# A change to a kernel

A Trainium2 kernel in Tile. Each change is traced through the code before it is run; then its result is given, and at the end why.

## The inputs

From the reference program:

~~~python
D_MODEL = 1024
BATCH = 1
SEQ = 512
DEPTH = 1
DEC_BATCH = 1
DEC_SEQ = 1024
PAST_LEN = 128
HEAD_DIM = 64
N_Q_HEADS = 8
N_KV_HEADS = 2
GROUP = N_Q_HEADS // N_KV_HEADS
ATTN_W = N_Q_HEADS * HEAD_DIM
KV_W = N_KV_HEADS * HEAD_DIM
POOL_WINDOWS = (2, 4, 8, 16)
POOL_CH = 128
POOL_W = POOL_CH * len(POOL_WINDOWS)
MIX_W = ATTN_W + POOL_W
IN_W = ATTN_W + 2 * KV_W + POOL_W
D_FF = 4 * D_MODEL
PLE_DIM = 256
GRID_W = 64
ROPE_THETA = 10000.0
ROPE_PAIRS = HEAD_DIM // 4
Q_BLOCK = 128
EPS = 1e-6
kernel_name = "hybrid_gqa_pool_encoder"
_drawn_inputs = setup_inputs
def setup_inputs(seed: int = 0) -> dict:
    key = jax.random.key(seed)
    ks = jax.random.split(key, 20)
    f32 = jnp.float32
    def nrm(k, shape, scale):
        return jax.random.normal(k, shape, f32) * scale
    def gain(k, shape):
        return 1.0 + 0.05 * jax.random.normal(k, shape, f32)
    return {
        "x_prompt": nrm(ks[0], (BATCH, SEQ, D_MODEL), 1.0),
        "x_sample": nrm(ks[1], (DEC_BATCH, DEC_SEQ, D_MODEL), 1.0),
        "p_prompt": nrm(ks[2], (DEPTH, BATCH, SEQ, PLE_DIM), 1.0),
        "p_sample": nrm(ks[3], (DEPTH, DEC_BATCH, DEC_SEQ, PLE_DIM), 1.0),
        "norm_mix_g": gain(ks[4], (DEPTH, D_MODEL)),
        "w_in": nrm(ks[5], (DEPTH, D_MODEL, IN_W), D_MODEL ** -0.5),
        "q_norm_g": gain(ks[6], (DEPTH, HEAD_DIM)),
        "k_norm_g": gain(ks[7], (DEPTH, HEAD_DIM)),
        "w_pool": nrm(ks[8], (DEPTH, len(POOL_WINDOWS), POOL_CH, POOL_CH), POOL_CH ** -0.5),
        "pool_scale": gain(ks[9], (DEPTH, POOL_W)),
        "w_out": nrm(ks[10], (DEPTH, MIX_W, D_MODEL), MIX_W ** -0.5),
        "norm_mlp_g": gain(ks[11], (DEPTH, D_MODEL)),
        "w_up": nrm(ks[12], (DEPTH, D_MODEL, D_FF), D_MODEL ** -0.5),
        "w_down": nrm(ks[13], (DEPTH, D_FF, D_MODEL), D_FF ** -0.5),
        "norm_ple_g": gain(ks[14], (DEPTH, D_MODEL)),
        "w_ple_gate": nrm(ks[15], (DEPTH, D_MODEL, D_MODEL), D_MODEL ** -0.5),
        "w_ple_proj": nrm(ks[16], (DEPTH, PLE_DIM, D_MODEL), PLE_DIM ** -0.5),
        "final_norm_g": gain(ks[17], (D_MODEL,)),
    }
def setup_inputs(seed=0):
    import zlib
    import numpy as np
    out = dict(_drawn_inputs(seed))
    spreads = {}
    factors = {'q_norm_g': 8.0, 'k_norm_g': 8.0, 'norm_ple_g': 24.969}
    for name, (base, spread) in spreads.items():
        noise = np.random.default_rng([zlib.crc32(name.encode()), seed]).standard_normal(out[name].shape)
        drawn = base * np.exp(spread * noise) if base else spread * noise
        out[name] = __import__('jax').numpy.asarray(drawn.astype(out[name].dtype))
    for name, factor in factors.items():
        out[name] = (out[name] * factor).astype(out[name].dtype)
    return out
~~~

## The kernel

This version passes the check below. Parts that the changes do not touch are left out, as marked.

~~~python
import math
from collections import deque
from contextlib import ExitStack
import concourse.bass as bass
import concourse.tile as tile
from concourse import mybir
from concourse._compat import with_exitstack
F32 = mybir.dt.float32
F32R = mybir.dt.float32r
AF = mybir.ActivationFunctionType
ALU = mybir.AluOpType
AX = mybir.AxisListType
PSUM = bass.MemoryType.PSUM
DRAM = bass.MemoryType.DRAM
NOSYNC = mybir.DependencyInfo(mybir.DependencyClass.NoSync, mybir.DependencyReason.DATA)
P = 128
D = 1024
KD = D // P
EPS = 1e-6
NQ, NKV, HD = 8, 2, 64
NH = NQ + NKV
WINDOWS = (2, 4, 8, 16)
PAD = 8
SEQS = ((0, 8), (8, 4))
NT = 12
NF = 32
CH = 512
# ... lines 28 to 35 stand in the diff
    class pe:
        @staticmethod
        def matmul(*a, **k):
            last_pe[0] = nc.tensor.matmul(*a, **k).ins
        @staticmethod
        def transpose(*a, **k):
            last_pe[0] = nc.tensor.transpose(*a, **k).ins
    def load(dst, src):
        ins = sy.dma_start(dst, src).ins
        if last_pe[0] is not None:
# ... lines 46 to 51 stand in the diff
    dram = ctx.enter_context(tc.tile_pool(name="dram", bufs=1, space=DRAM))
    pst = ctx.enter_context(tc.tile_pool(name="pst", bufs=2, space=PSUM))
    eng = mybir.EngineType
    ctx.enter_context(tc.manual_schedule(engines={eng.PE, eng.Activation, eng.DVE, eng.Pool}))
    def slot(shape, dt, name):
        n = math.prod(shape[1:])
        full = slots.tile([P, SLOT], dt, tag="s", name=name)
        v = full[:, 0:n]
        if len(shape) == 3:
            v = v.rearrange("p (a b) -> p a b", a=shape[1])
        elif len(shape) == 4:
            v = v.rearrange("p (a b c) -> p a b c", a=shape[1], b=shape[2])
        return v
    def tp_ps(name):
        return pst.tile([P, CH], F32, tag="tp", name=name)
    def psum_tags(**tags):
        pool = tc.alloc_tile_pool(name="ps_" + "_".join(tags), bufs=1, space=PSUM, reuse_waits="tile")
        def get(tag, name):
            return pool.tile([P, tags[tag][0] * CH], F32, tag=tag, name=name, bufs=tags[tag][1])
        return get, pool.release
    mhalf = const.tile([P, NH], F32, name="mhalf")
    gp.memset(mhalf, -0.5)
    def rstd_of(ss, eps, name, n=1):
        r = small.tile([P, NH], F32, tag="rstd", name=name, bufs=6)
        gp.tensor_scalar(r[:, :n], ss[:, :n], eps, None, op0=ALU.add)
        gp.tensor_tensor(r[:, :n], r[:, :n], mhalf[:, :n], op=ALU.pow)
        return r
# ... lines 79 to 85 stand in the diff
        raw = slot([P, KD, P], F32, f"xt{t}")
        for part in parts:
            load(raw[:, part], xT[t][:, part])
        return raw
    def split_x(t, raw, part=slice(0, KD)):
        if part.start == 0:
            xt[t] = [slot([P, KD, P], F32R, f"x{t}_{i}") for i in range(2)]
        hi, lo = (x[:, part] for x in xt[t])
        sc.copy(hi, raw[:, part])
        ve.tensor_tensor(lo, raw[:, part], as32(hi), op=ALU.subtract)
    def load_xn(t):
        nat = slot([P, D], F32, f"xn{t}")
        load(nat, xn[t * P:(t + 1) * P, :])
        return nat
    def stat_x(t, nat):
        ss = small.tile([P, 1], F32, tag="ss", name=f"ssx{t}")
        sc.activation(nat, nat, AF.Square, scale=1.0 / math.sqrt(D), accum_out=ss)
        rx[t] = rstd_of(ss, EPS, f"rx{t}")
    rx = {}
    w2raw = {}
    gmix_sb = const.tile([P, KD], F32, name="gmix_sb")
    def load_w(k):
        raw = slot([P, D], F32, f"w1r{k}")
        load(raw, w1[k])
        if k % 2 == 0:
            w2raw[k // 2] = slot([P, 2, 256], F32, f"w2r{k}")
            load(w2raw[k // 2], w2[k // 2])
            w2t = slot([P, 2, 2, 256], F32R, f"w2_{k}")
            W2[k], W2[k + 1] = [[w2t[:, b, i] for i in range(2)] for b in range(2)]
        W1[k] = [slot([P, D], F32R, f"w1_{k}_{i}") for i in range(2)]
        return raw, w2raw[k // 2][:, k % 2]
    def split_w(k, raws):
        g = gmix_sb[:, k:k + 1]
        for r, W in zip(raws, (W1[k], W2[k])):
            sc.activation(W[0], r, AF.Copy, scale=g)
            ve.scalar_tensor_tensor(W[1], r, g, as32(W[0]), op0=ALU.mult, op1=ALU.subtract)
    load(gmix_sb, g_mix)
    head, tail = slice(0, 2), slice(2, KD)
    x0 = load_x(0, (head,))
    raws = [load_w(0)]
    load(x0[:, tail], xT[0][:, tail])
# ... lines 127 to 131 left out
    for k in range(1, KD):
        if k + 1 < KD:
            raws.append(load_w(k + 1))
        split_w(k, raws[k])
        if k == 1:
            split_x(1, x1)
    n0, n1 = load_xn(0), load_xn(1)
    x2, n2 = load_x(2), load_xn(2)
    stat_x(0, n0)
    stat_x(1, n1)
    id_sb = const.tile([P, P], F32, name="id_sb")
# ... lines 143 to 148 stand in the diff
    load(edge_sb, edge)
    csr = slot([P, 2, 8, 32], F32, "csr")
    load(csr, cs)
    tab = {}
    for nm, g in (("q", q_g), ("k", k_g)):
        graw = small.tile([P, HD], F32, tag="graw", name=f"g{nm}", bufs=2)
        load(graw, g)
        if nm == "k":
            gp.tensor_scalar(graw, graw, 8.0, None, op0=ALU.mult)
        tb = slot([P, 2, 8, HD], F32, f"tab{nm}")
        for i in range(2):
            gp.tensor_tensor(
                tb[:, i].rearrange("p a (b c) -> p a b c", b=2),
                graw.rearrange("p (b c) -> p b c", b=2).unsqueeze(1).to_broadcast([P, 8, 2, 32]),
                csr[:, i].unsqueeze(2).to_broadcast([P, 8, 2, 32]), op=ALU.mult)
            tab[nm, i] = tb[:, i]
    def transpose4(dst, src):
        for i in range(4):
            pe.transpose(dst[:, i * P:(i + 1) * P], src[:, i * P:(i + 1) * P], id_sb)
    zs = {}
    def mm_k(t, k):
        if k == 0:
            zs[t] = ps("z", f"z{t}")
        z = zs[t]
        for i, (x_, w_) in enumerate(((0, 0), (0, 1), (1, 0))):
            st, sp = (k == 0 and i == 0), (k == KD - 1 and i == 2)
            x = xt[t][x_][:, k, :]
            pe.matmul(z[:, 0:512], x, W1[k][w_][:, 0:512], start=st, stop=sp)
            pe.matmul(z[:, 512:1024], x, W1[k][w_][:, 512:1024], start=st, stop=sp)
            pe.matmul(z[:, 1024:1280], x, W2[k][w_], start=st, stop=sp)
    ks, vs, uT = {}, {}, {}
    def start_chunk(c):
        ks[c] = [slot([P, NKV, CH], F32R, f"ks{c}_{i}") for i in range(2)]
        vs[c] = slot([P, 4, NKV, P], F32R, f"vs{c}")
    def start_u(c):
        two = [slot([P, 2, CH + 2 * PAD], F32, f"uT{c}{i}") for i in range(2)]
        uT[c] = two
        for i in range(2):
            if c != 1:
                gp.memset(two[i][:, :, 0:PAD], 0.0)
            if c != 0:
                gp.memset(two[i][:, :, PAD + CH:], 0.0)
    ev = {}
    def evac(t, s):
        j = t - SEQS[s][0]
        c, b = t // 4, t % 4
        z = zs.pop(t)
        xt.pop(t)
        r = rx.pop(t)[:, 0:1]
        s1 = slot([P, D], F32, f"ea{t}")
# ... lines 199 to 209 left out
        ve.tensor_tensor(a, qz, qz, op=ALU.mult)
        hs = small.tile([P, NH], F32, tag="hs", name=f"hs{t}", bufs=2)
        ve.tensor_reduce(hs, a, axis=AX.X, op=ALU.add)
# ... lines 213 to 216 left out
        ve.tensor_tensor(qz, qz, hr.unsqueeze(2).to_broadcast([P, NH, HD]), op=ALU.mult)
        for dst, i in ((a, 0), (qz, 1)):
# ... lines 219 to 228 left out
    def turn_u(t):
# ... lines 230 to 232 left out
        up = tp_ps(f"up{t}")
# ... lines 234 to 243 left out
    def turn_qk(t):
        c, b = t // 4, t % 4
        _, qd, kd, _ = ev.pop(t)
# ... lines 247 to 253 left out
        for e in range(2):
            h0, l0 = (0, HD) if e == 0 else (HD, 0)
            sc.copy(qs[h0:h0 + HD, :, e, :], qpv[h0:h0 + HD])
            ve.tensor_tensor(qs[l0:l0 + HD, :, e, :], qpv[h0:h0 + HD], as32(qs[h0:h0 + HD, :, e, :]),
                             op=ALU.subtract)
        sy.dma_start(qs_d[t], as32(qs).rearrange("p i e t -> p (i e t)"))
        kpv = kp[:, 0:NKV * P].rearrange("p (g t) -> p g t", g=NKV)
        kh, kl = ks[c]
        sc.copy(kh[:, :, b * P:(b + 1) * P], kpv)
        ve.tensor_tensor(kl[:, :, b * P:(b + 1) * P], kpv, as32(kh[:, :, b * P:(b + 1) * P]), op=ALU.subtract)
    wpt = slot([P, 2, 4 * P], F32R, "wp")
    wp = [wpt[:, i].rearrange("p (a b) -> p a b", a=4) for i in range(2)]
    wpr = slot([P, 4, P], F32, "wpr")
    load(wpr, w_pool)
    sc.copy(wp[0], wpr)
    gp.tensor_tensor(wp[1], wpr, as32(wp[0]), op=ALU.subtract)
    def pool_window(c, g):
        w, W_ = WINDOWS[g], CH + 2 * PAD
        src = uT[c][g // 2][:, g % 2]
        ab = slot([P, 2, W_], F32, f"win{c}{g}")
        cur, oth = ab[:, 0], ab[:, 1]
        lo, hi, h = 1, W_, 1
        gp.tensor_tensor(cur[:, lo:hi], src[:, lo - 1:hi - 1], src[:, lo:hi], op=ALU.add)
        yield
        while 2 * h < w:
            lo, hi = lo + h, hi - h
            gp.tensor_tensor(oth[:, lo:hi], cur[:, lo - h:hi - h], cur[:, lo + h:hi + h], op=ALU.add)
            cur, oth, h = oth, cur, 2 * h
            yield
        for at, e, here in ((PAD, 0, c != 1), (PAD + CH - h, PAD, c != 0)):
            if here:
                gp.tensor_tensor(cur[:, at:at + h], cur[:, at:at + h], edge_sb[:, g, e:e + h], op=ALU.mult)
        dd = cur[:, PAD:PAD + CH]
        gp.tensor_scalar(dd, dd, 1.0 / w, 1.0, op0=ALU.mult, op1=ALU.mult)
        yield
        gp.tensor_tensor(dd, dd, src[:, PAD:PAD + CH], op=ALU.subtract)
        yield
        dhl = slot([P, 2, CH], F32R, f"dhl{c}{g}")
        gp.tensor_scalar(dhl[:, 0], dd, 1.0, 1.0, op0=ALU.mult, op1=ALU.mult)
        yield
        gp.tensor_tensor(dhl[:, 1], dd, as32(dhl[:, 0]), op=ALU.subtract)
        products.append((c, g, dhl))
    products, windows = [], deque()
    def pool_step():
        while windows:
            try:
                return next(windows[0])
            except StopIteration:
                windows.popleft()
                return
    def pool_product(c, g, dhl):
        py = tp_ps(f"py{c}{g}")
        for i, (w_, d_) in enumerate(three([w[:, g, :] for w in wp], [dhl[:, 0], dhl[:, 1]])):
            pe.matmul(py, w_, d_, start=i == 0, stop=i == 2)
# ... lines 308 to 324 stand in the diff
        mm_k(0, k)
        mm_k(1, k - 1)
    evac(0, 0)
    mm_k(1, KD - 1)
    evac(1, 0)
    split_x(2, x2)
    stat_x(2, n2)
    nxt = load_x(3), load_xn(3)
    rotary(0)
    for t in range(2, NT):
        if t % 4 == 0:
            start_chunk(t // 4)
        for k in range(KD):
# ... lines 338 to 345 left out
            if k == 2 and t + 1 < NT:
                split_x(t + 1, nxt[0])
                stat_x(t + 1, nxt[1])
                if t + 2 < NT:
# ... lines 350 to 354 left out
            if k == 2 and t in (5, 8):
                windows.extend(pool_window(t // 4 - 1, g) for g in range(4))
            if k == 4 and products:
                pool_product(*products.pop(0))
            if k > 1:
                pool_step()
            if t == NT - 1 and k == 5:
# ... lines 362 to 364 left out
    ps, ps_free = psum_tags(s=(2, 2), acc=(1, 2))
    fill = deque()
    WO = {}
    hT = {}
    def load_wo(k):
        WO[k] = slot([P, D], F32, f"wor{k}")
        load(WO[k], w_out[k * P:(k + 1) * P, :])
    def split_wo(k):
        raw, WO[k] = WO[k], [slot([P, D], F32R, f"wo{k}_{i}") for i in range(2)]
        sc.copy(WO[k][0], raw)
        gp.tensor_tensor(WO[k][1], raw, as32(WO[k][0]), op=ALU.subtract)
    class Unit:
# ... lines 377 to 385 left out
        def score(self, j):
            hq, nch = self.g * 4 + j, self.nc
            S = ps("s", f"S{self.id}{j}")
            for c in range(nch):
                for i in range(2):
                    pe.matmul(S[:, c * CH:(c + 1) * CH], qsb[self.t][:, hq, :], ks[self.t0 // 4 + c][i][:, self.g, :],
                              start=i == 0, stop=i == 1)
            nm = small.tile([P, 1], F32, tag="nm", name=f"nm{self.id}{j}")
            ve.tensor_reduce(nm, S[:, :nch * CH], axis=AX.X, op=ALU.max, negate=True)
            self.S[j] = S, nm
        def soften(self, j):
            S, nm = self.S.pop(j)
            for c in range(self.nc):
                if j % 2 == 0:
                    self.pr[j // 2, c] = slot([P, 2, CH], F32, f"pr{self.id}{j}{c}")
                sc.activation(self.pr[j // 2, c][:, j % 2], S[:, c * CH:(c + 1) * CH], AF.Exp, bias=nm,
                              accum_out=self.sums[:, j, c:c + 1])
        def norm(self, j):
            rr = small.tile([P, 1], F32, tag="rr", name=f"rr{self.id}{j}")
            if self.nc == 2:
                ve.tensor_tensor(rr, self.sums[:, j, 0:1], self.sums[:, j, 1:2], op=ALU.add)
                ve.reciprocal(rr, rr)
            else:
                ve.reciprocal(rr, self.sums[:, j, 0:1])
            for c in range(self.nc):
                p = self.pr[j // 2, c][:, j % 2]
                gp.tensor_scalar(p, p, rr, 1.0, op0=ALU.mult, op1=ALU.mult)
        def turn(self, kt):
            tp = tp_ps(f"tp{self.id}{kt}")
            c, b = kt // 4, kt % 4
            for j in range(4):
                pe.transpose(tp[:, j * P:(j + 1) * P], self.pr[j // 2, c][:, j % 2, b * P:(b + 1) * P], id_sb)
            self.pt[kt] = tp
        def split(self, kt):
            tp, self.pt[kt] = self.pt[kt], slot([P, 2, CH], F32R, f"pt{self.id}{kt}")
            sc.copy(self.pt[kt][:, 0], tp)
            ve.tensor_tensor(self.pt[kt][:, 1], tp, as32(self.pt[kt][:, 0]), op=ALU.subtract)
        def weigh(self, kt):
            if kt == 0:
                self.o = ps("acc", f"o{self.id}")
            v = vs[self.t0 // 4 + kt // 4][:, kt % 4, self.g, :]
            pt = self.pt.pop(kt)
# ... lines 428 to 430 left out
        def finish(self):
            g, o = self.g, self.o
            ob = slot([P, D], F32, f"ob{self.id}")
            oc = ob[:, 512:768].rearrange("p (i t) -> p i t", i=2)
            sc.copy(ob[0:HD, 0:512], o[HD:P])
            ov = o.rearrange("p (i e t) -> p i e t", i=2, e=2)
            obv = ob[:, 0:512].rearrange("p (i e t) -> p i e t", i=2, e=2)
            for e in range(2):
# ... lines 439 to 483 stand in the diff
    def load_k():
        ks[2] = [slot([P, NKV, CH], F32R, f"ksr{i}") for i in range(2)]
        for d_, x in zip(kv_d, ks[2]):
            load(flat(x), d_)
    def load_v():
        vs[2] = slot([P, 4, NKV, P], F32R, "vsr")
        load(flat(vs[2]), kv_d[2])
    def product():
        pool_product(*products.pop(0))
# ... lines 493 to 500 stand in the diff
        if j == 0:
# ... lines 502 to 511 stand in the diff
        if last:
            last[0].soften(last[1])
        fresh = turning.pop(0) if turning else []
        if cur:
            cur.score(j)
        if last:
            last[0].norm(last[1])
# ... lines 519 to 525 stand in the diff
            un_.turn(kt)
        for un_, kt in fresh:
# ... lines 528 to 581 stand in the diff
            raw = slot([P, D], F32, f"w{nm}r{f}")
            load(raw, src)
            W.append(raw)
        WM[f] = W
    def split_mlp(f):
        for i, nm in enumerate("ud"):
            raw = WM[f][i]
            hl = [slot([P, D], F32R, f"w{nm}{i}_{f}") for i in range(2)]
            sc.copy(hl[0], raw)
            gp.tensor_tensor(hl[1], raw, as32(hl[0]), op=ALU.subtract)
            WM[f][i] = hl
    def up(f, c):
        pu = tp_ps(f"pu{f}{c}")
        for k in range(KD):
            sl = slice(k * P, (k + 1) * P)
            for i, (w_, m_) in enumerate(three([w[:, sl] for w in WM[f][0]], [mt(c, 0, k), mt(c, 1, k)])):
                pe.matmul(pu, w_, m_, start=k == 0 and i == 0, stop=k == KD - 1 and i == 2)
        a = small.tile([P, CH], F32, tag="ra", name=f"ra{f}{c}", bufs=1)
        r = slot([P, 2, CH], F32R, f"r{f}{c}")
        sc.activation(a, pu, AF.Relu)
        sc.activation(r[:, 0], a, AF.Square)
        gp.tensor_tensor(a, a, a, op=ALU.mult)
        rr_[f, c] = r
# ... lines 605 to 746 stand in the diff
    x = np.concatenate([f["x_sample"][0], f["x_prompt"][0]], 0)
    p = np.concatenate([f["p_sample"][0, 0], f["p_prompt"][0, 0]], 0)
    def tiles_T(a):
        return a.reshape(NT, P, a.shape[1] // P, P).transpose(0, 3, 2, 1)
    perm = np.concatenate([np.arange(0, 16), np.arange(32, 48), np.arange(16, 32), np.arange(48, 64)])
    w = f["w_in"][0]
    cols = np.concatenate([h_ * HD + perm for h_ in range(NH)] + [np.arange(NH * HD, 1280)])
    w = w[:, cols].reshape(KD, P, 1280)
    def rows(g):
        return np.broadcast_to(g, (P, g.shape[-1]))
    pos = np.arange(1024)
    inv = np.float32(10000.0) ** (-np.arange(16, dtype=np.float32) / np.float32(16))
    ang = np.concatenate([(pos // 64).astype(np.float32)[:, None] * inv,
                          (pos % 64).astype(np.float32)[:, None] * inv], 1)
    cs = np.stack([np.cos(ang), np.sin(ang)]).astype(np.float32)
    cs = cs.reshape(2, 8, P, 32).transpose(2, 0, 1, 3)
    edge = np.ones((4, 2 * PAD), np.float32)
    for g, win in enumerate(WINDOWS):
        half = win // 2
        for i in range(half):
            edge[g, i] = np.float32(win) / np.float32(i + half)
# ... lines 768 to 781 stand in the diff
    }
def kernel(**inputs):
    import numpy as _np
    import concourse.bacc as _bacc
    import concourse.tile as _tile
    from concourse import mybir as _mybir
    from concourse.bass_utils import run_bass_kernel_spmd as _run
    nc = _bacc.Bacc("TRN2", target_bir_lowering=False, num_devices=1)
    arrays, args = {}, []
    for name, a in _layout(inputs).items():
        a = _np.ascontiguousarray(a)
        arrays[f"in_{name}_dram"] = a
        args.append(nc.dram_tensor(f"in_{name}_dram", a.shape, _mybir.dt.from_np(a.dtype), kind="ExternalInput").ap())
    for i, (shape, dtype) in enumerate(_OUTS):
        dt = _mybir.dt.from_np(_np.dtype(dtype))
        args.append(nc.dram_tensor(f"out_{i}_dram", shape, dt, kind="ExternalOutput").ap())
# ... lines 798 to 801 stand in the diff
~~~

## The check

Each version is built for the chip and then run in the instruction-level simulator with its race detector on. The run must end, and the outputs must be finite and agree with the reference within bounds. A version can fail by a data race, a semaphore race, a deadlock, NaN or inf, wrong values, a read of memory that it has not written, or a refusal by the build. The simulator fills memory that was never written with NaN and refuses most reads of bytes that still belong to an earlier tile. Tile gives a tile its slot at its first write; tiles of one tag take their slots in the order in which the code first writes them, while other ready work may be reordered; a deadlock over slots is found when the kernel is built.

## Change 1, to the kernel above

~~~diff
--- before.py
+++ after.py
@@ -28,8 +28,8 @@
 SLOT = 2 * (CH + 2 * PAD)
 NSLOT = 49
 @with_exitstack
-def encoder_layer(ctx, tc, xT, xn, pT, w1, w2, w_pool, w_out, w_up, w_down, w_gate, w_proj,
-                  g_mix, g_ple, g_mlp, g_fin, q_g, k_g, p_scale, cs, edge, ident, y_prompt, y_sample):
+def encoder_layer(ctx, tc, xT, xn, xr, pT, w1, w2, w_pool, w_out, w_up, w_down, w_gate, w_proj,
+                  g_mix, g_ple, g_mlp, g_fin, q_g, k_g, p_scale, cs, edge, ident, y_out):
     nc = tc.nc
     last_pe = [None]
     ve, sc, gp, sy = nc.vector, nc.scalar, nc.gpsimd, nc.sync
@@ -46,6 +46,8 @@
             tc.add_manual_dep(ins, last_pe[0].name, NOSYNC, reason="not before its turn")
     def as32(ap):
         return ap.bitcast(F32)
+    def flat(ap):
+        return as32(ap).rearrange("p a b -> p (a b)" if len(ap.shape) == 3 else "p a b c -> p (a b c)")
     const = ctx.enter_context(tc.tile_pool(name="const", bufs=1))
     small = ctx.enter_context(tc.tile_pool(name="small", bufs=4))
     slots = ctx.enter_context(tc.tile_pool(name="slots", bufs=NSLOT))
@@ -79,7 +81,7 @@
     def three(a, b):
         return ((a[0], b[0]), (a[0], b[1]), (a[1], b[0]))
     qs_d = [dram.tile([P, NQ * P], F32, name=f"qs_d{t}") for t in range(NT)]
-    yT_d = [[dram.tile([P, 4, CH], F32, name=f"yT_d{c}_{i}") for i in range(2)] for c in range(3)]
+    yT_d = [[dram.tile([P, D], F32, name=f"yT_d{c}_{g}") for g in range(4)] for c in range(3)]
     ps, ps_free = psum_tags(z=(3, 2))
     xt, W1, W2 = {}, {}, {}
     def load_x(t, parts=(slice(0, KD),)):
@@ -143,6 +145,15 @@
     load(id_sb, ident)
     gple_sb = const.tile([P, KD], F32, name="gple_sb")
     load(gple_sb, g_ple)
+    gmlp_sb = const.tile([P, KD], F32, name="gmlp_sb")
+    load(gmlp_sb, g_mlp)
+    gfin_sb = const.tile([P, KD], F32, name="gfin_sb")
+    load(gfin_sb, g_fin)
+    mean_sb = const.tile([P, 1], F32, name="mean_sb")
+    gp.memset(mean_sb, 1.0 / D)
+    ones_sb = const.tile([P, P], F32R, name="ones_sb")
+    gp.memset(as32(ones_sb), 1.0)
+    gp.tensor_scalar(ones_sb, as32(ones_sb), 1.0, 1.0, op0=ALU.mult, op1=ALU.mult)
     psc_sb = const.tile([P, 4], F32, name="psc_sb")
     load(psc_sb, p_scale)
     edge_sb = const.tile([P, 4, 2 * PAD], F32, name="edge_sb")
@@ -308,17 +319,11 @@
         y = slot([P, 2, CH], F32R, f"y{c}{g}")
         sc.activation(y[:, 0], py, AF.Copy, scale=psc_sb[:, g:g + 1])
         ve.scalar_tensor_tensor(y[:, 1], py, psc_sb[:, g:g + 1], as32(y[:, 0]), op0=ALU.mult, op1=ALU.subtract)
-        for i in range(2):
-            sy.dma_start(yT_d[c][i][:, g, :], as32(y[:, i]))
-    cat, qsb = {}, {}
+        sy.dma_start(yT_d[c][g], flat(y))
+    qsb = {}
     def load_q(t):
         qsb[t] = slot([P, NQ, P], F32R, f"qb{t}")
         load(as32(qsb[t]).rearrange("p h t -> p (h t)"), qs_d[t])
-    def load_cat(t):
-        cat[t] = [slot([P, KD, P], F32R, f"cat{t}_{i}") for i in range(2)]
-        b = t % 4
-        for i in range(2):
-            load(as32(cat[t][i][:, 4:8, :]), yT_d[t // 4][i][:, :, b * P:(b + 1) * P])
     start_chunk(0)
     mm_k(0, 0)
     for k in range(1, KD):
@@ -439,45 +444,98 @@
                 ve.tensor_tensor(oc[e * HD:(e + 1) * HD], ov[0:HD, :, e, :], obv[0:HD, :, e, :], op=ALU.add)
             self.oc = oc
         def join(self):
-            g, oc = self.g, self.oc
-            ch, cl = (x[:, 2 * g:2 * g + 2, :] for x in cat[self.t])
+            g, oc, (p, b) = self.g, self.oc, divmod(self.t, 2)
+            if p not in cat:
+                cat[p] = [slot([P, 4, 2 * P], F32R, f"cat{p}_{i}") for i in range(2)]
+            ch, cl = (x[:, 2 * g:2 * g + 2, b * P:(b + 1) * P] for x in cat[p])
             sc.copy(ch, oc)
             gp.tensor_tensor(cl, oc, as32(ch), op=ALU.subtract)
-            if g == NKV - 1:
-                fill.extend(out_proj(self.t))
-    rm, later = {}, []
-    def stat_h(t, nm):
-        junk = slot([P, D], F32, f"jk{nm}{t}")
-        ss = small.tile([P, 1], F32, tag="ss", name=f"ss{nm}{t}")
-        sc.activation(junk, hT[t], AF.Square, scale=1.0 / math.sqrt(D), accum_out=ss)
-        r = small.tile([P, 1], F32, tag="r" + nm, name=f"r{nm}{t}", bufs=NT)
-        gp.tensor_scalar(r, ss, EPS, None, op0=ALU.add)
-        gp.tensor_tensor(r, r, mhalf[:, 0:1], op=ALU.pow)
-        return r
-    def out_proj(t):
+            if g == NKV - 1 and b == 1:
+                fill.extend(heads_out(p))
+    cat, yb = {}, {}
+    chores = deque()
+    def step(n=1):
+        while n and chores:
+            try:
+                next(chores[0])
+                n -= 1
+            except StopIteration:
+                chores.popleft()
+    def rsqrt_rows(parts, w, dst, name):
+        n = w // P
+        ss = tp_ps(f"ss{name}")
+        for b in range(n):
+            for i, part in enumerate(parts):
+                pe.matmul(ss[:, b:b + 1], part[:, b * P:(b + 1) * P], mean_sb, start=i == 0, stop=i == len(parts) - 1)
+        r = small.tile([P, 4], F32, tag="rs", name=f"rs{name}", bufs=2)
+        ve.tensor_scalar(r[:, :n], ss[:, :n], EPS, None, op0=ALU.add)
+        gp.tensor_tensor(r[:, :n], r[:, :n], mhalf[:, :n], op=ALU.pow)
+        rh = small.tile([P, 2, 4], F32R, tag="rh", name=f"rh{name}", bufs=2)
+        gp.tensor_scalar(rh[:, 0, :n], r[:, :n], 1.0, 1.0, op0=ALU.mult, op1=ALU.mult)
+        gp.tensor_tensor(rh[:, 1, :n], r[:, :n], as32(rh[:, 0, :n]), op=ALU.subtract)
+        dg = slot([P, 2, w], F32R, f"dg{name}")
+        for i, e in ((0, gp), (1, ve)):
+            e.tensor_tensor(dg[:, i].rearrange("p (a b) -> p a b", a=n), id_sb.unsqueeze(1).to_broadcast([P, n, P]),
+                            as32(rh[:, i, :n]).unsqueeze(2).to_broadcast([P, n, P]), op=ALU.mult)
+        yield
+        bc = tp_ps(f"bc{name}")
+        for i in range(2):
+            pe.matmul(bc[:, :w], ones_sb, dg[:, i], start=i == 0, stop=i == 1)
+        sc.copy(dst, bc[:, :w])
+        yield
+    bcs = {}
+    def stat(c, nm):
+        acc = slot([P, 2, CH], F32, f"sq{nm}{c}")
+        sc.activation(acc, hT[c][0], AF.Square)
+        yield
+        for a in range(1, 4):
+            sq = slot([P, 2, CH], F32, f"sq{nm}{c}{a}")
+            sc.activation(sq, hT[c][a], AF.Square)
+            ve.tensor_tensor(acc, acc, sq, op=ALU.add)
+            yield
+        bcs[nm, c] = acc[:, 1]
+        yield from rsqrt_rows([acc[:, 0], acc[:, 1]], CH, acc[:, 1], f"{nm}{c}")
+    def load_pool(c):
+        yb[c] = [slot([P, 2, CH], F32R, f"yb{c}{g}") for g in range(4)]
+        for g in range(4):
+            load(flat(yb[c][g]), yT_d[c][g])
+    def load_h(c, a):
+        hT.setdefault(c, {})[a] = slot([P, 2, CH], F32, f"h{c}{a}")
+        load(hT[c][a], xr[c, a])
+    def pool_out(c):
         st = {}
-        def piece(half, q):
+        def piece(d, q):
             def go():
-                sl = slice(half * CH, (half + 1) * CH)
-                if half == 0 and q == 0:
-                    hT[t] = slot([P, D], F32, f"h{t}")
-                    load(hT[t], xn[t * P:(t + 1) * P, :])
+                h = hT[c][d // 2][:, d % 2]
                 if q == 0:
-                    st[half] = ps("acc", f"po{t}{half}")
-                for k in ((4, 5), (6, 7), (0, 1), (2, 3))[q]:
-                    for i, (x_, w_) in enumerate(three([c[:, k, :] for c in cat[t]], [w[:, sl] for w in WO[k]])):
-                        pe.matmul(st[half], x_, w_, start=k == 4 and i == 0, stop=k == 3 and i == 2)
-                if q == 3:
-                    ve.tensor_tensor(hT[t][:, sl], st[half], hT[t][:, sl], op=ALU.add)
-                    if half == 1:
-                        later.append(lambda: rm.__setitem__(t, stat_h(t, "m")))
+                    st[d] = ps("acc", f"pp{c}{d}")
+                    if d % 2 == 0 and d < KD - 2:
+                        load_h(c, d // 2 + 1)
+                for g in (2 * q, 2 * q + 1):
+                    ws = [w[:, d * P:(d + 1) * P] for w in WO[4 + g]]
+                    for i, (w_, y_) in enumerate(three(ws, [yb[c][g][:, 0], yb[c][g][:, 1]])):
+                        pe.matmul(st[d], w_, y_, start=g == 0 and i == 0, stop=g == 3 and i == 2)
+                if q == 1:
+                    ve.tensor_tensor(h, st[d], h, op=ALU.add)
             return go
-        return [piece(half, q) for half in range(2) for q in range(4)]
+        return [piece(d, q) for d in range(KD) for q in range(2)]
+    def heads_out(p):
+        c, sl = p // 2, slice(p % 2 * 2 * P, (p % 2 + 1) * 2 * P)
+        def piece(d):
+            def go():
+                h = hT[c][d // 2][:, d % 2, sl]
+                po = ps("acc", f"po{p}{d}")[:, 0:2 * P]
+                for k in range(4):
+                    ws = [w[:, d * P:(d + 1) * P] for w in WO[k]]
+                    for i, (w_, x_) in enumerate(three(ws, [x[:, k, :] for x in cat[p]])):
+                        pe.matmul(po, w_, x_, start=k == 0 and i == 0, stop=k == 3 and i == 2)
+                ve.tensor_tensor(h, po, h, op=ALU.add)
+                if d == KD - 1 and p % 2:
+                    chores.append(stat(c, "m"))
+            return go
+        return [piece(d) for d in range(KD)]
     units = [(s, t, g) for s in range(2) for t in range(SEQS[s][0], sum(SEQS[s])) for g in range(NKV)]
-    load_cat(0)
     kv_d = [dram.tile([P, D], F32, name=f"kv_d{i}") for i in range(3)]
-    def flat(ap):
-        return as32(ap).rearrange("p a b -> p (a b)" if len(ap.shape) == 3 else "p a b c -> p (a b c)")
     def store_kv():
         for d_, x in zip(kv_d, (*ks.pop(2), vs.pop(2))):
             sy.dma_start(d_, flat(x))
@@ -493,8 +551,21 @@
     first_prompt = 4 * NKV * SEQS[0][1]
     extras = {1: (lambda: turn_u(NT - 1),), 3: (lambda: rotary(NT - 1),), 8: (lambda: turn_qk(NT - 1), store_kv),
               first_prompt - 2: (load_k,), first_prompt: (load_v,)}
-    wo_order = (4, 5, 6, 7, 0, 1, 2, 3)
+    for k in range(4, 8):
+        load_wo(k)
+    load_pool(0)
+    load_h(0, 0)
+    def also(*acts):
+        return lambda: [act() for act in acts]
+    wo_in = [also(lambda: [load_wo(k) for k in range(4)])] + [lambda k=k: split_wo(k) for k in range(4)]
+    wo_back = [also(lambda: [load_wo(k) for k in range(4, 8)], lambda: load_pool(2), lambda: load_h(2, 0))]
+    wo_back += [lambda k=k: split_wo(k) for k in range(4, 8)]
+    pool1 = pool_out(1)
+    pool0 = pool_out(0)
+    pool0[12] = also(pool0[12], lambda: load_pool(1), lambda: load_h(1, 0))
+    fill.extend(pool0 + pool1 + wo_in)
     windows.extend(pool_window(2, g) for g in range(4))
+    WO_BACK, WO_SPLIT = 68, {0: 4, 1: 5, 2: 6, 3: 7}
     turning, lag, last, done = [], [], None, []
     for at in range(4 * len(units) + 6):
         idx, j = divmod(at, 4)
@@ -502,10 +573,9 @@
             cur = Unit(*units[idx]) if idx < len(units) else None
             if cur and cur.g == 0 and cur.t + 1 < NT:
                 load_q(cur.t + 1)
-        if cur and cur.g == 0 and j == 2:
-            load_cat(cur.t)
-        if at < 16 and at % 2 == 0:
-            load_wo(wo_order[at // 2])
+        if at == WO_BACK:
+            fill.extend(wo_back)
+            fill.extend(pool_out(2))
         for un_ in done:
             un_.finish()
         joining = done
@@ -519,7 +589,7 @@
             if last[1] == 3:
                 n = last[0].n
                 turning += [[(last[0], kt) for kt in range(i * n // 4, (i + 1) * n // 4)] for i in range(4)]
-        filled = bool(fill)
+        filled = bool(fill) and at >= 4
         if filled:
             done = [un_ for un_, kt in lag if un_.weigh(kt)]
         for un_, kt in fresh:
@@ -528,54 +598,40 @@
             un_.split(kt)
         for un_ in joining:
             un_.join()
-        for go in later:
-            go()
-        later.clear()
         if not filled:
             done = [un_ for un_, kt in lag if un_.weigh(kt)]
-        for _ in range(1 if cur else 2):
-            if fill:
-                fill.popleft()()
+        if at >= 4:
+            for _ in range(1 if cur else 2):
+                if fill:
+                    fill.popleft()()
         lag = fresh
         last = (cur, j) if cur else None
         for go in extras.get(at, ()):
             go()
-        if 2 <= at < 18 and at % 2 == 0:
-            split_wo(wo_order[at // 2 - 1])
+        if at in WO_SPLIT:
+            split_wo(WO_SPLIT[at])
         if at > 3:
             if products:
                 pool_product(*products.pop(0))
             pool_step()
+            step()
     for un_ in done:
         un_.finish()
         un_.join()
-    mT, WM, rr_, ms = {}, {}, {}, {}
-    gm = slot([P, D], F32, "gm")
-    load(gm, g_mlp)
+    mT, WM, rr_ = {}, {}, {}
     def mt(c, i, k):
         return mT[c, i, k // 2][:, k % 2, :]
-    def prep_m(t, on_pool=False):
-        m = ms[t] = slot([P, D], F32, f"mn{t}")
-        if on_pool:
-            gp.tensor_scalar(m, hT[t], rm[t], 1.0, op0=ALU.mult, op1=ALU.mult)
-            gp.tensor_tensor(m, m, gm, op=ALU.mult)
-        else:
-            ve.scalar_tensor_tensor(m, hT[t], rm[t], gm, op0=ALU.mult, op1=ALU.mult)
-    def prep_turn(t):
-        c, b = t // 4, t % 4
-        if b == 0:
+    def prep(c):
+        for a in range(4):
+            m = slot([P, 2, CH], F32, f"mn{c}{a}")
+            for e in range(2):
+                ve.scalar_tensor_tensor(m[:, e], hT[c][a][:, e], gmlp_sb[:, 2 * a + e:2 * a + e + 1], bcs["m", c],
+                                        op0=ALU.mult, op1=ALU.mult)
             for i in range(2):
-                for a in range(4):
-                    mT[c, i, a] = slot([P, 2, CH], F32R, f"m{c}_{i}_{a}")
-        m = ms.pop(t)
-        for q in range(2):
-            tp = tp_ps(f"mt{t}{q}")
-            transpose4(tp, m[:, q * CH:(q + 1) * CH])
-            tpv = tp.rearrange("p (a k t) -> p a k t", a=2, k=2)
-            for a in range(2):
-                hi, lo = (mT[c, i, 2 * q + a][:, :, b * P:(b + 1) * P] for i in range(2))
-                sc.copy(hi, tpv[:, a])
-                ve.tensor_tensor(lo, tpv[:, a], as32(hi), op=ALU.subtract)
+                mT[c, i, a] = slot([P, 2, CH], F32R, f"m{c}_{i}_{a}")
+            sc.copy(mT[c, 0, a], m)
+            gp.tensor_tensor(mT[c, 1, a], m, as32(mT[c, 0, a]), op=ALU.subtract)
+            yield
     def load_mlp(f):
         W = []
         for nm, src in (("u", w_up[f]), ("d", w_down[f * P:(f + 1) * P, :])):
@@ -605,142 +661,166 @@
         low.append(lambda: ve.tensor_tensor(r[:, 1], a, as32(r[:, 0]), op=ALU.subtract))
     def down(f, c):
         r = rr_.pop((f, c))
-        for b in range(4):
-            t = c * 4 + b
-            pd = ps("d", f"pd{f}{t}")
-            bs = slice(b * P, (b + 1) * P)
-            for i, (x_, w_) in enumerate(three([r[:, 0, bs], r[:, 1, bs]], WM[f][1])):
-                for half in range(2):
-                    sl = slice(half * CH, (half + 1) * CH)
-                    pe.matmul(pd[:, sl], x_, w_[:, sl], start=i == 0, stop=i == 2)
-            ve.tensor_tensor(hT[t], pd, hT[t], op=ALU.add)
-            if b == 1 and low:
+        for a in range(4):
+            pd = ps("d", f"pd{f}{c}{a}")
+            for e in range(2):
+                d = 2 * a + e
+                ws = [w[:, d * P:(d + 1) * P] for w in WM[f][1]]
+                for i, (w_, x_) in enumerate(three(ws, [r[:, 0], r[:, 1]])):
+                    pe.matmul(pd[:, e * CH:(e + 1) * CH], w_, x_, start=i == 0, stop=i == 2)
+            ve.tensor_tensor(hT[c][a], pd.rearrange("p (a b) -> p a b", a=2), hT[c][a], op=ALU.add)
+            if a == 1 and low:
                 low.popleft()()
     low = deque()
-    EARLY = 5
-    for i in range(100):
-        if not fill and i >= 3 * EARLY:
-            break
-        if i % 3 == 0 and i // 3 < EARLY:
-            prep_m(i // 3)
-        if i % 3 == 2 and i // 3 < EARLY:
-            prep_turn(i // 3)
-        if i == 4:
-            load_mlp(0)
-        if i == 9:
+    load_mlp(0)
+    chores.append(prep(0))
+    at = 0
+    while fill:
+        fill.popleft()()
+        step()
+        if at == 3:
             split_mlp(0)
-        if i == 10:
+        if at == 4:
             load_mlp(1)
-        for go in later:
-            go()
-        later.clear()
-        if fill:
-            fill.popleft()()
-    for go in later:
-        go()
+        at += 1
     ps_free()
     ps, ps_free = psum_tags(d=(2, 3))
     split_mlp(1)
-    turns = deque(range(EARLY, NT))
-    prep_m(EARLY, True)
-    def prep_next():
-        if turns:
-            t = turns.popleft()
-            if t + 1 < NT:
-                prep_m(t + 1, True)
-            prep_turn(t)
+    chores.extend(prep(c) for c in (1, 2))
+    while (0, 1, 3) not in mT:
+        step()
     for c in range(3):
-        for step in (up, down):
+        while (c, 1, 3) not in mT:
+            step()
+        for what in (up, down):
             for f in range(2):
-                step(f, c)
+                what(f, c)
                 if low:
                     low.popleft()()
-                prep_next()
+                step(3)
         if c == 1:
             load_mlp(2)
     split_mlp(2)
+    WG, WP, gin = {}, {}, {}
+    def load_g(k):
+        WG[k] = slot([P, D], F32, f"wgr{k}")
+        load(WG[k], w_gate[k * P:(k + 1) * P, :])
+    def split_g(k):
+        raw, WG[k] = WG[k], [slot([P, D], F32R, f"wg{k}_{i}") for i in range(2)]
+        g = gple_sb[:, k:k + 1]
+        sc.activation(WG[k][0], raw, AF.Copy, scale=g)
+        ve.scalar_tensor_tensor(WG[k][1], raw, g, as32(WG[k][0]), op0=ALU.mult, op1=ALU.subtract)
+    def load_p(k):
+        WP[k] = slot([P, D], F32, f"wpr{k}")
+        load(WP[k], w_proj[k * P:(k + 1) * P, :])
+    def split_p(k):
+        raw, WP[k] = WP[k], [slot([P, D], F32R, f"wpj{k}_{i}") for i in range(2)]
+        sc.copy(WP[k][0], raw)
+        gp.tensor_tensor(WP[k][1], raw, as32(WP[k][0]), op=ALU.subtract)
+    def gate_in(c):
+        raw = slot([P, 2, CH], F32, f"pr{c}")
+        load(raw, pT[c])
+        hl = gin[c, "h"] = []
+        for a in range(4):
+            hl.append([slot([P, 2, CH], F32R, f"hg{c}{a}_{i}") for i in range(2)])
+            sc.copy(hl[a][0], hT[c][a])
+            gp.tensor_tensor(hl[a][1], hT[c][a], as32(hl[a][0]), op=ALU.subtract)
+            yield
+        pp = gin[c, "p"] = [slot([P, 2, CH], F32R, f"pp{c}_{i}") for i in range(2)]
+        sc.copy(pp[0], raw)
+        gp.tensor_tensor(pp[1], raw, as32(pp[0]), op=ALU.subtract)
+        yield
+        yield from stat(c, "g")
     order = [(f, c) for f in range(2, NF) for c in range(3)]
     for i, (f, c) in enumerate(order):
         up(f, c)
-        if c == 0 and f + 1 < NF:
-            load_mlp(f + 1)
-        elif c == 1 and f + 1 < NF:
-            split_mlp(f + 1)
+        if f + 1 < NF:
+            if c == 0:
+                load_mlp(f + 1)
+            elif c == 1:
+                split_mlp(f + 1)
+        elif c == 0:
+            load_p(0), load_p(1), load_g(0), load_g(1)
+        elif c == 1:
+            load_g(2), load_g(3), load_g(4), load_g(5)
+        else:
+            load_g(6), load_g(7)
+            step(2)
         if i:
             down(*order[i - 1])
         elif low:
             low.popleft()()
+        if f == NF - 1:
+            if c == 0:
+                split_p(0), split_p(1), split_g(0), split_g(1)
+            elif c == 1:
+                split_g(2), split_g(3), split_g(4), split_g(5)
+                chores.append(gate_in(0))
+            else:
+                split_g(6), split_g(7)
+                step(3)
     down(*order[-1])
     ps_free()
     ps, ps_free = psum_tags(g=(1, 6))
-    WG, WP = [], []
-    for k in range(KD):
-        raw = slot([P, D], F32, f"wgr{k}")
-        load(raw, w_gate[k * P:(k + 1) * P, :])
-        WG.append([slot([P, D], F32R, f"wg{k}_{i}") for i in range(2)])
-        g = gple_sb[:, k:k + 1]
-        sc.activation(WG[k][0], raw, AF.Copy, scale=g)
-        ve.scalar_tensor_tensor(WG[k][1], raw, g, as32(WG[k][0]), op0=ALU.mult, op1=ALU.subtract)
-    for k in range(2):
-        raw = slot([P, D], F32, f"wpr{k}")
-        load(raw, w_proj[k * P:(k + 1) * P, :])
-        WP.append([slot([P, D], F32R, f"wpj{k}_{i}") for i in range(2)])
-        sc.copy(WP[k][0], raw)
-        gp.tensor_tensor(WP[k][1], raw, as32(WP[k][0]), op=ALU.subtract)
-    gf = slot([P, D], F32, "gf")
-    load(gf, g_fin)
-    gt = {}
-    def gate_in(t):
-        pp = slot([P, 4, 2, P], F32R, f"pp{t}")
-        raw = slot([P, 2, P], F32, f"pr{t}")
-        load(raw, pT[t])
-        sc.copy(pp[:, 0], raw)
-        gp.tensor_tensor(pp[:, 1], raw, as32(pp[:, 0]), op=ALU.subtract)
-        junk = slot([P, D], F32, f"jk{t}")
-        ss = small.tile([P, 1], F32, tag="ss", name=f"ssg{t}")
-        sc.activation(junk, hT[t], AF.Square, scale=1.0 / math.sqrt(D), accum_out=ss)
-        r = rstd_of(ss, EPS, f"rg{t}")
-        hl = [slot([P, D], F32R, f"hg{t}_{i}") for i in range(2)]
-        for q in range(2):
-            tp = tp_ps(f"ht{t}{q}")
-            sl = slice(q * CH, (q + 1) * CH)
-            transpose4(tp, hT[t][:, sl])
-            sc.copy(hl[0][:, sl], tp)
-            ve.tensor_tensor(hl[1][:, sl], tp, as32(hl[0][:, sl]), op=ALU.subtract)
-        gt[t] = (pp, r, hl, junk)
-    def gate(t):
-        pp, r, hl, sig = gt.pop(t)
-        ss = small.tile([P, 2], F32, tag="ssf", name=f"ssf{t}")
-        sq = slot([P, D], F32, f"sq{t}")
-        for half in range(2):
-            sl = slice(half * CH, (half + 1) * CH)
-            pj = ps("g", f"pj{t}{half}")
-            for k in range(2):
-                for i, (x_, w_) in enumerate(three([pp[:, a, k, :] for a in range(2)], [w[:, sl] for w in WP[k]])):
-                    pe.matmul(pj, x_, w_, start=k == 0 and i == 0, stop=k == 1 and i == 2)
-            pg = ps("g", f"pg{t}{half}")
-            for k in range(KD):
-                ksl = slice(k * P, (k + 1) * P)
-                for i, (x_, w_) in enumerate(three([x[:, ksl] for x in hl], [w[:, sl] for w in WG[k]])):
-                    pe.matmul(pg, x_, w_, start=k == 0 and i == 0, stop=k == KD - 1 and i == 2)
-            if half == 0 and t + 1 < NT:
-                gate_in(t + 1)
-            sc.activation(sig[:, sl], pg, AF.Sigmoid, scale=r[:, 0:1])
-            ve.tensor_tensor(sig[:, sl], pj, sig[:, sl], op=ALU.mult)
-            ve.tensor_tensor(hT[t][:, sl], hT[t][:, sl], sig[:, sl], op=ALU.add)
-            sc.activation(sq[:, sl], hT[t][:, sl], AF.Square, scale=1.0 / math.sqrt(D), accum_out=ss[:, half:half + 1])
-        gp.tensor_tensor(ss[:, 0:1], ss[:, 0:1], ss[:, 1:2], op=ALU.add)
-        r3 = rstd_of(ss, EPS, f"rf{t}")
-        dst, b = (y_sample, t) if t < 8 else (y_prompt, t - 8)
-        for half in range(2):
-            sl = slice(half * CH, (half + 1) * CH)
-            ve.scalar_tensor_tensor(hT[t][:, sl], hT[t][:, sl], r3[:, 0:1], gf[:, sl], op0=ALU.mult, op1=ALU.mult)
-            sy.dma_start(dst[0, b * P:(b + 1) * P, sl], hT[t][:, sl])
-    gate_in(0)
-    for t in range(NT):
-        gate(t)
+    def gate(c, o, w, d, sq):
+        cols, tok = slice(d * P, (d + 1) * P), slice(o, o + w)
+        a, e = divmod(d, 2)
+        pj = ps("g", f"pj{c}{o}{d}")[:, :w]
+        for k in range(2):
+            ws = [x[:, cols] for x in WP[k]]
+            for i, (w_, x_) in enumerate(three(ws, [x[:, k, tok] for x in gin[c, "p"]])):
+                pe.matmul(pj, w_, x_, start=k == 0 and i == 0, stop=k == 1 and i == 2)
+        pg = ps("g", f"pg{c}{o}{d}")[:, :w]
+        for k in range(KD):
+            ws = [x[:, cols] for x in WG[k]]
+            for i, (w_, x_) in enumerate(three(ws, [x[:, k % 2, tok] for x in gin[c, "h"][k // 2]])):
+                pe.matmul(pg, w_, x_, start=k == 0 and i == 0, stop=k == KD - 1 and i == 2)
+        while c not in gated:
+            step()
+        s = slot([P, w], F32, f"s{c}{o}{d}")
+        h = hT[c][a][:, e, tok]
+        ve.tensor_tensor(s, pg, bcs["g", c][:, tok], op=ALU.mult)
+        sc.activation(s, s, AF.Sigmoid)
+        ve.tensor_tensor(s, pj, s, op=ALU.mult)
+        ve.tensor_tensor(h, h, s, op=ALU.add)
+        sc.activation(s, h, AF.Square)
+        if d == 0:
+            sq.append(s)
+        elif d < KD - 1:
+            gp.tensor_tensor(sq[0], sq[0], s, op=ALU.add)
+        else:
+            sq.append(s)
+    def finish(c, o, w, sq):
+        tok = slice(o, o + w)
+        r = slot([P, w], F32, f"fr{c}{o}")
+        yield from rsqrt_rows(sq, w, r, f"f{c}{o}")
+        for a in range(4):
+            for e in range(2):
+                h = hT[c][a][:, e, tok]
+                ve.scalar_tensor_tensor(h, h, gfin_sb[:, 2 * a + e:2 * a + e + 1], r, op0=ALU.mult, op1=ALU.mult)
+            sy.dma_start(y_out[c, a][:, :, tok], hT[c][a][:, :, tok])
+            yield
+    gated = set()
+    def ready(c):
+        gated.add(c)
+        yield
+    chores.append(ready(0))
+    groups = ((0, 0, CH), (1, 0, CH), (2, 0, CH // 2), (2, CH // 2, CH // 2))
+    for c, o, w in groups:
+        sq = []
+        for d in range(KD):
+            gate(c, o, w, d, sq)
+            if d == 0 and o == 0 and c < 2:
+                chores.extend((gate_in(c + 1), ready(c + 1)))
+            step(2)
+        chores.append(finish(c, o, w, sq))
+    while chores:
+        step()
     ps_free()
-_OUTS = [((1, 512, 1024), "float32"), ((1, 1024, 1024), "float32")]
+_OUTS = [((3, 4, P, 2, CH), "float32")]
+def _unlayout(y):
+    y = y.transpose(0, 4, 1, 3, 2).reshape(1, NT * P, D)
+    return y[:, 1024:], y[:, :1024]
 def _layout(inputs):
     import numpy as np
     f = {k: np.asarray(v) for k, v in inputs.items()}
@@ -768,14 +848,15 @@
             edge[g, PAD + i] = np.float32(win) / np.float32(win - i)
     edge = np.broadcast_to(edge, (P, 4, 2 * PAD))
     return {
-        "xT": tiles_T(x), "xn": x, "pT": tiles_T(p),
+        "xT": tiles_T(x), "xn": x, "xr": x.reshape(3, CH, 4, 2, P).transpose(0, 2, 4, 3, 1),
+        "pT": p.reshape(3, CH, 2, P).transpose(0, 3, 2, 1),
         "w1": w[:, :, :1024], "w2": w[:, :, 1024:].reshape(4, 2, P, 256).transpose(0, 2, 1, 3),
         "w_pool": f["w_pool"][0].transpose(1, 0, 2),
         "w_out": f["w_out"][0],
         "w_up": f["w_up"][0].reshape(KD, P, NF, P).transpose(2, 1, 0, 3).reshape(NF, P, D),
         "w_down": f["w_down"][0], "w_gate": f["w_ple_gate"][0], "w_proj": f["w_ple_proj"][0],
         "g_mix": f["norm_mix_g"][0].reshape(KD, P).T, "g_ple": f["norm_ple_g"][0].reshape(KD, P).T,
-        "g_mlp": rows(f["norm_mlp_g"][0]), "g_fin": rows(f["final_norm_g"]),
+        "g_mlp": f["norm_mlp_g"][0].reshape(KD, P).T, "g_fin": f["final_norm_g"].reshape(KD, P).T,
         "q_g": rows(f["q_norm_g"][0][perm]), "k_g": rows(f["k_norm_g"][0][perm]),
         "p_scale": f["pool_scale"][0].reshape(4, P).T,
         "cs": cs, "edge": edge, "ident": np.eye(P, dtype=np.float32),
@@ -798,4 +879,4 @@
     with _tile.TileContext(nc) as tc:
         encoder_layer(tc, *args)
     r = _run(nc, [arrays], core_ids=[0])
-    return tuple(r.results[0][f"out_{i}_dram"] for i in range(len(_OUTS)))
+    return _unlayout(r.results[0]["out_0_dram"])
~~~

### Trace

1. Hunks in order.
 - Signature: gains `xr`, and one `y_out` replaces two outputs. `flat` moves up.
 - `yT_d`: twelve DRAM tiles `[P, D]`.
 - Const: `gmlp_sb`, `gfin_sb`, `mean_sb`, `ones_sb` added.
 - `pool_product`: one store per (c, g). `load_cat` is gone.
 - `join`, `rsqrt_rows`, `stat`, `load_pool`, `load_h`, `pool_out`, `heads_out`: h is kept transposed in four `[P, 2, CH]` slots per chunk; PSUM tags `acc` and `tp`.
 - Unit loop: new fill list, `WO_BACK = 68`, `WO_SPLIT`.
 - `prep` replaces `prep_m` and `prep_turn`; `down` produces transposed output in tag `d`.
 - Gate part: `gate_in(c)` per chunk, `gate`, `finish`, `ready`, tag `g` (1 bank, 6 buffers).
 - `_layout`, `_unlayout`, return value.

2. Layout. `xr` is `x.reshape(3, CH, 4, 2, P).transpose(0, 2, 4, 3, 1)`, which is `[c, a, p, e, tok]` with channel (2a+e)*128+p. `load_h` takes `xr[c, a]` as `[P, 2, CH]`. `_unlayout` transposes (0, 4, 1, 3, 2) to `[c, tok, a, e, p]`, the same channel order. Sample rows are 0 to 1023, and it returns prompt first, matching the old `_OUTS` order. This closes.

3. SBUF total. The slots take 49 * 1056 * 4 = 206976 B. Rounding small tiles to 32 B, printed const tiles make 64+32+512+32+32+32+32+512+32+256 = 1536 B. Small tags are rstd 384, graw 512, hs 128, ra 2048, ss 128, nm 128, rr 128, rs 64, rh 64, and sums about 128: 3712 B. The sum is 212224 B, against 224-16 = about 208 KiB by the Trainium skill's SBUF page. It fits on the printed tiles; growth is only +736 for new tiles and -512 for `rm` and `ssf`. The exact sum depends on left-out allocations.

4. Is `yT_d[1]` read before it is written? Windows take 5+6+7+8 = 26 steps per chunk. From t = 5 to 11 there are 42 steps by the printed lines, so chunk 1 has 10 left, taken at 4 to 13; product (1, 3) is issued at 14. `pool0[12]` pops at 16 and calls `load_pool(1)`. Chunk 2 steps run 14 to 39, its last product is at 40, and its load is at 68. The DRAM accesses are tracked in that order, so this closes.

5. WO contents. `WO_SPLIT` splits 4 to 7 at 0 to 3; pool pieces start at 4. Pieces 0 to 31 end at 35, `wo_in` loads 0 to 3 at 36 and splits at 37 to 40. `heads_out(0)` is queued at 22 behind them, and runs 41 to 48. `wo_back` starts at 68; `heads_out(3)` is queued at 70 and still finds WO 0 to 3. Each split precedes its reader.

6. PSUM. In the unit loop `acc` holds one `o` and one `pp` or `po`: two buffers. `finish` for the old `o` precedes the next unit's `weigh(0)`. After it, `d` takes 2*3 = 6 banks plus `tp` 2, total 8. Later `g` takes 6 plus 2. In `rsqrt_rows` four one-column groups share a bank, each closed before the next. By the Trainium skill's PSUM page `first_mm` clears bits and not data, so finished columns survive.

7. Arithmetic of `rsqrt_rows`. `mean_sb` is 1/D and the parts cover 8 channel blocks, so `ss` is the mean square per token. `dg[p, a*128+b]` is id[p, b]*r[p, a]; the all-ones product places r of each token on every partition. For `finish`, `sq[0]` sums d = 0 to 6 and `sq[1]` is d = 7. Values close. Pool operands here are all SBUF; reads of `ss` and `bc` are on Vector and Scalar.

8. MLP slots. At the last first-three pass: hT 12, mT 24, WM[0] and WM[1] 8, raw WM[2] 2, r 2, total 48 of 49. `prep(1)` finishes during c = 0 (12 steps: 5 of stat, 4, 3), before `down` touches `hT[1]`. `prep(2)` ends in c = 1. This fits.

9. Entry to the gate. In f = 31, c = 2, five steps of `gate_in(0)` run, after `down(31, 0)`. They create `hg0a_i` (8 slots) and `pp0_i` (2). When `down(*order[-1])` is over, live slots are: hT 12, WG 8*2 = 16, WP 2*2 = 4, gin[0] 10. Total 42. Each `[P, 2, CH]` tile is 1024 elements, one slot.

10. Gate group (0, 0, 512), d = 0. `while c not in gated: step()` runs `stat(0, "g")`, whose `acc` stays as `bcs["g", 0]`: 43. `s` for d = 0 becomes `sq[0]` and stays until `finish`: 44. Temporaries `sq`, `dg` are released.

11. Then `if d == 0 and o == 0 and c < 2: chores.extend((gate_in(c + 1), ready(c + 1)))` and `step(2)`. The first step loads raw `pr1` (45), whose readers come only after a = 3, and writes `hg10_0`, `hg10_1` (47). The second writes `hg11_0`, `hg11_1` (49). All 49 slots are held.

12. d = 1 calls `slot([P, w], F32, "s001")`, first written by `ve.tensor_tensor(s, pg, bcs["g", c][:, tok], op=ALU.mult)`. That is a 50th live tile. Can any of the 49 be freed first? WG and WP are read by all later groups. hT is read until each chunk's `finish`. `bcs` and `sq[0]` are read again in this group. `pr1` and the `hg1` tiles wait for later steps. gin[0] is read by `pg` matmuls of every d up to 7.

13. Could TensorE run ahead to d = 7 and release gin[0]? Each d takes two of six `g` buffers. d = 1, 2, 3 can fill them once d = 0 is evacuated. d = 4 needs the buffers of d = 1, whose `pg` is read only by the multiply waiting for a slot. So the matmuls at d = 7 are never reached.

14. Could the count be one too high? Even then the next `step(2)` writes `hg12_*` and `hg13_*`, four more, and the following step adds `pp1_*`, all before d = 7. Full demand is 32 + 20 + 1 + 1 + working tiles, at least 54. The margin does not depend on one temporary. The retired scheme held five slots per token tile; per chunk it is ten plus raw, and `NSLOT = 49` is unchanged.

15. Weighing. Layout, DRAM order, weight residency, PSUM banks and the row statistics close. The slot demand in the gate exceeds the pool on every schedule, since program order on TensorE and the six `g` buffers block the only releases. The build is expected to find a cycle: the d = 1 multiply waits for a slot, the slot for d = 7 matmuls, and those for the multiply's PSUM release. The forecast is a deadlock over slots.

Verdict before the run: it deadlocks (chance of passing: 4 in 100).

### Result

The version deadlocked.

~~~text
DeadlockException: Deadlock detected!
Tile s001_13083 (needed by I-13084, InstTensorTensor from kernel.py::782) is waiting for a slot of tag 's' of pool 'slots' (bufs=49); all of that tag's slots are held by h00_1918, h01_2024, h02_2208, h03_2412, h10_2622, h11_2808, h12_2995, h13_3188, h20_5165, h21_5294, h22_5412, h23_5530, hg00_0_12873, hg00_1_12874, hg01_0_12877, hg01_1_12878, hg02_0_12922, hg02_1_12923, hg03_0_12926, hg03_1_12927, hg10_0_13043, hg10_1_13044, hg11_0_13047, hg11_1_13048, pp0_0_12930, pp0_1_12931, pr1_13041, s000_13035, sqg0_13002, wg0_0_12742, wg0_1_12743, wg1_0_12746, wg1_1_12747, wg2_0_12821, wg2_1_12822, wg3 [cut]
Tile pj004_13188 (needed by I-13189, InstMatmult from kernel.py::39) is waiting for a slot of tag 'g' of pool 'ps_g' (bufs=6); all of that tag's slots are held by pg001_13058, pg002_13105, pg003_13150, pj001_13051, pj002_13098, pj003_13143.
If the tiles on a line above must be live at the same time, raise bufs= for their tag or give some of them another tag.
  line 879, in kernel: with _tile.TileContext(nc) as tc:
~~~

## Trying a fix

Steps 11 to 14 found this fault. `s001` finds all 49 slots held, `hg10_0` to `hg11_1` and `pr1` among them, while `pj004` finds six `g` buffers held. The repair must postpone `gate_in(c + 1)` until chunk c's last matmuls, and complete its inputs before their first reader.

~~~diff
--- before.py
+++ after.py
@@ -766,4 +766,6 @@
         cols, tok = slice(d * P, (d + 1) * P), slice(o, o + w)
         a, e = divmod(d, 2)
+        while (c, "p") not in gin:
+            step()
         pj = ps("g", f"pj{c}{o}{d}")[:, :w]
         for k in range(2):
@@ -811,5 +813,5 @@
         for d in range(KD):
             gate(c, o, w, d, sq)
-            if d == 0 and o == 0 and c < 2:
+            if d == KD - 1 and o == 0 and c < 2:
                 chores.extend((gate_in(c + 1), ready(c + 1)))
             step(2)
~~~

Chunk c's ten `gin` slots now have their last reads before the next chunk's ten are written. In code order the peak is 46: 32 for hT, WG and WP, 10 inputs, two old `sq`, one `bcs` and one working tile. The new loop finishes `gin[c, "p"]` before `pj`, and its chores are queued by then. The remaining risk is a value or PSUM fault after the deadlock, since the changed arithmetic has not run yet. Chance of passing: 85 in 100.

The patched version passed the check.

The run confirms that the reordered staging removes the deadlock and that the outputs agree with the reference; the patched version was not run on a chip. The patch cures the fault for the check. It gives up most of the overlap of `gate_in(1)`, `gate_in(2)` and their `stat` with the preceding group, and puts `finish(0)` and `finish(1)` behind that work.

## Why change 1 failed

The deciding rule comes from the message and the code: a tag has `bufs` slots, and when all of them are held a new tile waits for the last access to a tile that holds one. Before the change, `gate_in(t + 1)` staged one token tile: two such tiles kept eight slots beside the 33 of `hT`, `WG`, `WP` and `gf`, which left room for `sq` and the raw tile.

On a chip. The build stops while the instructions are being ordered, so no program exists and nothing reaches a chip.

The trace in hindsight. The forecast was right. Steps 9 to 13 decided it and hold. In the aside of step 14, "held five slots per token tile" counts the short-lived raw tile: the old `gt[t]` kept four slots (`pp`, two of `hl`, `junk`). Step 3 rested on left-out allocations ("sums about 128"), and step 4 on a loop with left-out lines. The result settles the doubt in step 14 about a count one too high: it was exact at 49. The first build stopped before it could test steps 2, 4, 5 and 7. The patched version leaves the code of those steps as it was and passes, which agrees with their conclusions for layout, DRAM order, `WO` contents and arithmetic.

To carry over. When per-tile staging becomes per-chunk staging in a shared slot tag, add up both chunks' staged tiles and all else that is live at the prefetch point. Where the sum exceeds the slots, check that the old chunk's last readers can run without waiting, through their engine's order or a full PSUM tag, on a tile that needs one of the slots they would free.
